# Moving layer-0 query-tile normalisation into the attention head loop, with the modulation and pool-mixing background work shifted one head later

A Trainium2 kernel in Tile, reviewed for correctness before it was run.

## The reference

~~~python
import jax, jax.numpy as jnp
from jax import lax
import numpy as np
D_MODEL = 1024
BATCH = 1
SEQ = 128
DEPTH = 2
DEC_BATCH = 1
DEC_SEQ = 1024
PAST_LEN = 128
GRID_W = 64
N_ADA = 6
D_FF = 4 * D_MODEL
EPS = 1e-6
NEG_INF = -1e30
Q_BLOCK = 128
ROPE_THETA = 10000.0
POOL_WIDTH = D_MODEL // 2
POOL_WINDOWS = (2, 4, 8, 16)
N_POOL_GROUPS = len(POOL_WINDOWS)
POOL_GROUP = POOL_WIDTH // N_POOL_GROUPS
MLA_HEADS = 8
MLA_NOPE = 64
MLA_ROPE = 32
MLA_QK = MLA_NOPE + MLA_ROPE
MLA_V = 64
Q_LORA = 256
KV_LORA = 128
SPLIT0 = (POOL_WIDTH, POOL_WIDTH + Q_LORA, POOL_WIDTH + Q_LORA + KV_LORA)
IN0_WIDTH = POOL_WIDTH + Q_LORA + KV_LORA + MLA_ROPE
OUT0_WIDTH = POOL_WIDTH + MLA_HEADS * MLA_V
NA_HEADS = 16
NA_HEAD_DIM = D_MODEL // NA_HEADS
NA_KH = 8
NA_KW = 16
kernel_name = "hybrid_pool_mla_natten_diffusion_step"
def rms_norm(x, w):
    xf = x.astype(jnp.float32)
    y = xf * lax.rsqrt(jnp.mean(xf * xf, axis=-1, keepdims=True) + EPS)
    return (y * w.astype(jnp.float32)).astype(x.dtype)
def ada_modulation(cond, w_ada, b_ada):
    m = jax.nn.silu(cond) @ w_ada + b_ada
    return jnp.split(m[:, None, :], N_ADA, axis=-1)
def modulate(x, norm_w, shift, scale):
    return rms_norm(x, norm_w) * (1 + scale) + shift
def channel_mixer(h, w1, w2):
    return jnp.square(jax.nn.relu(h @ w1)) @ w2
def axial_rope(x):
    S = x.shape[1]
    t = jnp.arange(S)
    half = x.shape[-1] // 2
    inv_freq = jnp.power(ROPE_THETA, -jnp.arange(0, half, 2, dtype=jnp.float32) / half)
    xf = x.astype(jnp.float32)
    def rotate(xa, pos):
        ang = pos.astype(jnp.float32)[:, None] * inv_freq[None, :]
        cos = jnp.cos(ang)[None, :, None, :]
        sin = jnp.sin(ang)[None, :, None, :]
        x1, x2 = xa[..., : half // 2], xa[..., half // 2:]
        return jnp.concatenate([x1 * cos - x2 * sin, x1 * sin + x2 * cos], axis=-1)
    y = jnp.concatenate([rotate(xf[..., :half], t // GRID_W), rotate(xf[..., half:], t % GRID_W)], axis=-1)
    return y.astype(x.dtype)
def blocked_attention(q, k, v, scale):
    B, S, H, Dq = q.shape
    nblk = S // Q_BLOCK
    qb = jnp.moveaxis(q.reshape(B, nblk, Q_BLOCK, H, Dq), 1, 0)
    def one_block(qblk):
        s = jnp.einsum('bqhd,bkhd->bhqk', qblk, k, preferred_element_type=jnp.float32) * scale
        p = jax.nn.softmax(s, axis=-1).astype(v.dtype)
        return jnp.einsum('bhqk,bkhd->bqhd', p, v)
    out = lax.map(one_block, qb)
    return jnp.moveaxis(out, 0, 1).reshape(B, S, H, v.shape[-1])
def pool_mixer(u, w_pool, pool_scale):
    B, S, _ = u.shape
    ug = u.astype(jnp.float32).reshape(B, S, N_POOL_GROUPS, POOL_GROUP)
    cs = jnp.concatenate([jnp.zeros((B, 1, N_POOL_GROUPS, POOL_GROUP), jnp.float32), jnp.cumsum(ug, axis=1)], axis=1)
    t = jnp.arange(S)
    outs = []
    for g, win in enumerate(POOL_WINDOWS):
        lo = jnp.clip(t - win // 2, 0, S)
        hi = jnp.clip(t - win // 2 + win, 0, S)
        csg = cs[:, :, g]
        mean = (csg[:, hi] - csg[:, lo]) / (hi - lo).astype(jnp.float32)[None, :, None]
        outs.append(mean - ug[:, :, g])
    pooled = jnp.stack(outs, axis=2)
    mixed = jnp.einsum('bsgc,gcd->bsgd', pooled, w_pool.astype(jnp.float32))
    return (mixed.reshape(B, S, POOL_WIDTH) * pool_scale.astype(jnp.float32)).astype(u.dtype)
def mla_split(h, w_in, q_lora_norm, kv_lora_norm, w_q_up, mla_q_norm):
    B, S, _ = h.shape
    a_in, q_lat, kv_lat, k_rope = jnp.split(h @ w_in, SPLIT0, axis=-1)
    q = (rms_norm(q_lat, q_lora_norm) @ w_q_up).reshape(B, S, MLA_HEADS, MLA_QK)
    q = rms_norm(q, mla_q_norm)
    ckv = rms_norm(kv_lat, kv_lora_norm)
    return a_in, q, ckv, k_rope
def mla_keys_values(ckv, k_rope, w_kv_up, mla_k_norm):
    B, L, _ = ckv.shape
    kv = (ckv @ w_kv_up).reshape(B, L, MLA_HEADS, MLA_NOPE + MLA_V)
    k_nope, v = kv[..., :MLA_NOPE], kv[..., MLA_NOPE:]
    k = jnp.concatenate([k_nope, jnp.broadcast_to(k_rope[:, :, None, :], (B, L, MLA_HEADS, MLA_ROPE))], axis=-1)
    return rms_norm(k, mla_k_norm), v
def rope_tail(x):
    return jnp.concatenate([x[..., :MLA_NOPE], axial_rope(x[..., MLA_NOPE:])], axis=-1)
def pool_mla_context(h, w_in, q_lora_norm, kv_lora_norm, w_q_up, w_kv_up, mla_q_norm, mla_k_norm,
                     w_pool, pool_scale, w_out):
    B, S, _ = h.shape
    a_in, q, ckv, k_rope = mla_split(h, w_in, q_lora_norm, kv_lora_norm, w_q_up, mla_q_norm)
    k, v = mla_keys_values(ckv, k_rope, w_kv_up, mla_k_norm)
    attn = blocked_attention(q, k, v, MLA_QK ** -0.5).reshape(B, S, MLA_HEADS * MLA_V)
    out = jnp.concatenate([pool_mixer(a_in, w_pool, pool_scale), attn], axis=-1) @ w_out
    return out, ckv, k_rope
def pool_mla_latent(h, ckv_ctx, krope_ctx, w_in, q_lora_norm, kv_lora_norm, w_q_up, w_kv_up, mla_q_norm,
                    mla_k_norm, w_pool, pool_scale, w_out):
    B, S, _ = h.shape
    a_in, q, ckv, k_rope = mla_split(h, w_in, q_lora_norm, kv_lora_norm, w_q_up, mla_q_norm)
    k_lat, v_lat = mla_keys_values(ckv, k_rope, w_kv_up, mla_k_norm)
    k_ctx, v_ctx = mla_keys_values(ckv_ctx, krope_ctx, w_kv_up, mla_k_norm)
    q = rope_tail(q)
    k = jnp.concatenate([rope_tail(k_lat), k_ctx], axis=1)
    v = jnp.concatenate([v_lat, v_ctx], axis=1)
    attn = blocked_attention(q, k, v, MLA_QK ** -0.5).reshape(B, S, MLA_HEADS * MLA_V)
    return jnp.concatenate([pool_mixer(a_in, w_pool, pool_scale), attn], axis=-1) @ w_out
def na_qkv(h, w_in, na_q_norm, na_k_norm):
    B, S, _ = h.shape
    q, k, v = jnp.split(h @ w_in, 3, axis=-1)
    shp = (B, S, NA_HEADS, NA_HEAD_DIM)
    return rms_norm(q.reshape(shp), na_q_norm), rms_norm(k.reshape(shp), na_k_norm), v.reshape(shp)
def neighbourhood_attention(q, k, v, k_ctx, v_ctx, rel_bias):
    B, S, H, D = q.shape
    rows = S // GRID_W
    kh = min(NA_KH, rows)
    kw = NA_KW
    scale = D ** -0.5
    qg = q.reshape(B, rows, GRID_W, H, D)
    kg = k.reshape(B, rows, GRID_W, H, D)
    vg = v.reshape(B, rows, GRID_W, H, D)
    qcol = jnp.arange(GRID_W)
    kcol = jnp.arange(GRID_W)
    col_start = jnp.clip(qcol - kw // 2, 0, GRID_W - kw)
    col_mask = (kcol[None, :] >= col_start[:, None]) & (kcol[None, :] < col_start[:, None] + kw)
    dc_idx = jnp.clip(kcol[None, :] - qcol[:, None] + NA_KW - 1, 0, 2 * NA_KW - 2)
    bias_cols = rel_bias.astype(jnp.float32)[:, :, dc_idx]
    def one_row(r):
        rs = jnp.clip(r - kh // 2, 0, rows - kh)
        kb = lax.dynamic_slice_in_dim(kg, rs, kh, axis=1)
        vb = lax.dynamic_slice_in_dim(vg, rs, kh, axis=1)
        qr = lax.dynamic_index_in_dim(qg, r, axis=1, keepdims=False)
        dr_idx = rs + jnp.arange(kh) - r + NA_KH - 1
        bias = jnp.take(bias_cols, dr_idx, axis=1)
        bias = jnp.where(col_mask[None, None], bias, NEG_INF).transpose(0, 2, 1, 3)
        s_loc = jnp.einsum('bqhd,bikhd->bhqik', qr, kb, preferred_element_type=jnp.float32) * scale + bias[None]
        s_ctx = jnp.einsum('bqhd,blhd->bhql', qr, k_ctx, preferred_element_type=jnp.float32) * scale
        s = jnp.concatenate([s_loc.reshape(B, H, GRID_W, kh * GRID_W), s_ctx], axis=-1)
        p = jax.nn.softmax(s, axis=-1).astype(v.dtype)
        p_loc = p[..., : kh * GRID_W].reshape(B, H, GRID_W, kh, GRID_W)
        p_ctx = p[..., kh * GRID_W:]
        return (jnp.einsum('bhqik,bikhd->bqhd', p_loc, vb)
                + jnp.einsum('bhql,blhd->bqhd', p_ctx, v_ctx))
    out = lax.map(one_row, jnp.arange(rows))
    return jnp.moveaxis(out, 0, 1).reshape(B, S, H, D)
def na_context(h, w_in, na_q_norm, na_k_norm, w_out):
    B, S, _ = h.shape
    q, k, v = na_qkv(h, w_in, na_q_norm, na_k_norm)
    attn = blocked_attention(q, k, v, NA_HEAD_DIM ** -0.5).reshape(B, S, D_MODEL)
    return attn @ w_out, k, v
def na_latent(h, k_ctx, v_ctx, w_in, na_q_norm, na_k_norm, rel_bias, w_out):
    B, S, _ = h.shape
    q, k, v = na_qkv(h, w_in, na_q_norm, na_k_norm)
    attn = neighbourhood_attention(q, k, v, k_ctx, v_ctx, rel_bias).reshape(B, S, D_MODEL)
    return attn @ w_out
def setup_inputs(seed: int = 0) -> dict:
    key = jax.random.key(seed)
    keys = jax.random.split(key, 48)
    counter = [0]
    def nk():
        counter[0] += 1
        return keys[counter[0] - 1]
    def nrm(shape, s=1.0):
        return s * jax.random.normal(nk(), shape, jnp.float32)
    def dense(shape, fan_in, s=1.0):
        return nrm(shape, s * fan_in ** -0.5)
    def gain(shape):
        return 1.0 + nrm(shape, 0.05)
    return {
        "x_prompt": nrm((BATCH, SEQ, D_MODEL)),
        "x_sample": nrm((DEC_BATCH, DEC_SEQ, D_MODEL)),
        "cache_l0_mla_ckv": nrm((DEC_BATCH, PAST_LEN, KV_LORA)),
        "cache_l0_mla_krope": nrm((DEC_BATCH, PAST_LEN, MLA_ROPE)),
        "cache_l1_na_k": nrm((DEC_BATCH, PAST_LEN, NA_HEADS, NA_HEAD_DIM)),
        "cache_l1_na_v": nrm((DEC_BATCH, PAST_LEN, NA_HEADS, NA_HEAD_DIM)),
        "c": nrm((DEC_BATCH, D_MODEL)),
        "c_ctx": nrm((D_MODEL,)),
        "w_ada_l0": dense((D_MODEL, N_ADA * D_MODEL), D_MODEL, 0.5),
        "b_ada_l0": nrm((N_ADA * D_MODEL,), 0.02),
        "norm_mix_l0": gain((D_MODEL,)),
        "norm_mlp_l0": gain((D_MODEL,)),
        "w_mlp1_l0": dense((D_MODEL, D_FF), D_MODEL),
        "w_mlp2_l0": dense((D_FF, D_MODEL), D_FF),
        "w_in_l0": dense((D_MODEL, IN0_WIDTH), D_MODEL),
        "q_lora_norm_l0": gain((Q_LORA,)),
        "kv_lora_norm_l0": gain((KV_LORA,)),
        "w_q_up_l0": dense((Q_LORA, MLA_HEADS * MLA_QK), Q_LORA),
        "w_kv_up_l0": dense((KV_LORA, MLA_HEADS * (MLA_NOPE + MLA_V)), KV_LORA),
        "mla_q_norm_l0": gain((MLA_QK,)),
        "mla_k_norm_l0": gain((MLA_QK,)),
        "w_pool_l0": dense((N_POOL_GROUPS, POOL_GROUP, POOL_GROUP), POOL_GROUP),
        "pool_scale_l0": gain((POOL_WIDTH,)),
        "w_out_l0": dense((OUT0_WIDTH, D_MODEL), OUT0_WIDTH),
        "w_ada_l1": dense((D_MODEL, N_ADA * D_MODEL), D_MODEL, 0.5),
        "b_ada_l1": nrm((N_ADA * D_MODEL,), 0.02),
        "norm_mix_l1": gain((D_MODEL,)),
        "norm_mlp_l1": gain((D_MODEL,)),
        "w_mlp1_l1": dense((D_MODEL, D_FF), D_MODEL),
        "w_mlp2_l1": dense((D_FF, D_MODEL), D_FF),
        "w_in_l1": dense((D_MODEL, 3 * D_MODEL), D_MODEL),
        "na_q_norm_l1": gain((NA_HEAD_DIM,)),
        "na_k_norm_l1": gain((NA_HEAD_DIM,)),
        "rel_bias_l1": nrm((NA_HEADS, 2 * NA_KH - 1, 2 * NA_KW - 1), 0.2),
        "w_out_l1": dense((D_MODEL, D_MODEL), D_MODEL),
    }
def reference(x_prompt, x_sample, cache_l0_mla_ckv, cache_l0_mla_krope, cache_l1_na_k, cache_l1_na_v, c, c_ctx,
              w_ada_l0, b_ada_l0, norm_mix_l0, norm_mlp_l0, w_mlp1_l0, w_mlp2_l0,
              w_in_l0, q_lora_norm_l0, kv_lora_norm_l0, w_q_up_l0, w_kv_up_l0, mla_q_norm_l0, mla_k_norm_l0,
              w_pool_l0, pool_scale_l0, w_out_l0,
              w_ada_l1, b_ada_l1, norm_mix_l1, norm_mlp_l1, w_mlp1_l1, w_mlp2_l1,
              w_in_l1, na_q_norm_l1, na_k_norm_l1, rel_bias_l1, w_out_l1):
    ada_w = (w_ada_l0, w_ada_l1)
    ada_b = (b_ada_l0, b_ada_l1)
    norm_mix = (norm_mix_l0, norm_mix_l1)
    norm_mlp = (norm_mlp_l0, norm_mlp_l1)
    mlp1 = (w_mlp1_l0, w_mlp1_l1)
    mlp2 = (w_mlp2_l0, w_mlp2_l1)
    p0 = (w_in_l0, q_lora_norm_l0, kv_lora_norm_l0, w_q_up_l0, w_kv_up_l0, mla_q_norm_l0, mla_k_norm_l0,
          w_pool_l0, pool_scale_l0, w_out_l0)
    xp = x_prompt
    xs = x_sample
    new_state = []
    for i in range(DEPTH):
        sh1_p, sc1_p, g1_p, sh2_p, sc2_p, g2_p = ada_modulation(c_ctx[None, :], ada_w[i], ada_b[i])
        sh1_s, sc1_s, g1_s, sh2_s, sc2_s, g2_s = ada_modulation(c, ada_w[i], ada_b[i])
        hp = modulate(xp, norm_mix[i], sh1_p, sc1_p)
        hs = modulate(xs, norm_mix[i], sh1_s, sc1_s)
        if i % 2 == 0:
            mp, ckv_new, krope_new = pool_mla_context(hp, *p0)
            ms = pool_mla_latent(hs, cache_l0_mla_ckv, cache_l0_mla_krope, *p0)
            new_state += [ckv_new, krope_new]
        else:
            mp, k_new, v_new = na_context(hp, w_in_l1, na_q_norm_l1, na_k_norm_l1, w_out_l1)
            ms = na_latent(hs, cache_l1_na_k, cache_l1_na_v, w_in_l1, na_q_norm_l1, na_k_norm_l1,
                           rel_bias_l1, w_out_l1)
            new_state += [k_new, v_new]
        xp = xp + g1_p * mp
        xs = xs + g1_s * ms
        xp = xp + g2_p * channel_mixer(modulate(xp, norm_mlp[i], sh2_p, sc2_p), mlp1[i], mlp2[i])
        xs = xs + g2_s * channel_mixer(modulate(xs, norm_mlp[i], sh2_s, sc2_s), mlp1[i], mlp2[i])
    y_prompt = xp
    y_sample = xs
    return (y_prompt, y_sample, *new_state)
_drawn_inputs = setup_inputs
def setup_inputs(seed=0):
    import zlib
    import numpy as np
    out = dict(_drawn_inputs(seed))
    spreads = {}
    factors = {'cache_l0_mla_ckv': 8.0,
     'cache_l0_mla_krope': 8.0,
     'cache_l1_na_k': 3.456,
     'cache_l1_na_v': 2.733,
     'q_lora_norm_l0': 8.0,
     'mla_q_norm_l0': 8.0,
     'mla_k_norm_l0': 8.0,
     'pool_scale_l0': 5.823,
     'norm_mlp_l1': 3.145,
     'na_q_norm_l1': 8.0,
     'rel_bias_l1': 8.0}
    for name, (base, spread) in spreads.items():
        noise = np.random.default_rng([zlib.crc32(name.encode()), seed]).standard_normal(out[name].shape)
        drawn = base * np.exp(spread * noise) if base else spread * noise
        out[name] = __import__('jax').numpy.asarray(drawn.astype(out[name].dtype))
    for name, factor in factors.items():
        out[name] = (out[name] * factor).astype(out[name].dtype)
    return out
~~~

## The kernel before

This version passed the check below.

Parts that the change does not touch are left out, as marked.

~~~python
from itertools import islice
from contextlib import ExitStack
import numpy as np
import concourse.bass as bass
import concourse.tile as tile
from concourse import mybir
from concourse._compat import with_exitstack
F32 = mybir.dt.float32
F32R = mybir.dt.float32r
AF = mybir.ActivationFunctionType
ALU = mybir.AluOpType
AX = mybir.AxisListType
PSUM = bass.MemoryType.PSUM
P = 128
D = 1024
KD = 8
SEQ = 128
NS = 1024
TOK = NS + SEQ
CH = 384
NCH = 3
HC = 288
EPS = 1e-6
FF = 4096
NSLOT = 36
NOSYNC = mybir.DependencyInfo(mybir.DependencyClass.NoSync, mybir.DependencyReason.DATA)
LAG = 4
EDGE, EDGE_POOL = (0, 1), (1, 2, 4, 5, 6, 7)
XS, PSH, OW, OA, OB = (11, 11, 12, 12, 13, 13, 14, 14), (14, 14, 15, 15), 10, 10, 6
NBG = 4
QBG = 1
NEARLY = 2
GRID = 64
ROWS = NS // GRID
ROPE_THETA = 10000.0
NA_SCALE = 0.125
NEG = -1e30
ORDER = np.arange(NS).reshape(ROWS, 8, 8).transpose(1, 0, 2).reshape(-1)
def chunk_parts(ch, w=CH):
    a, b = ch * w, (ch + 1) * w
    out = []
    if a < NS:
        out.append((a, min(b, NS), 0))
    if b > NS:
        out.append((max(a, NS), b, 1))
    return out
class Slots:
# ... lines 48 to 50 left out
    def alloc(self, name, dt=F32):
# ... lines 52 to 54 left out
        t = self.pool.tile([P, TOK], dt, tag=f"s{i}", name=f"{name}_{self.clock}")
# ... lines 56 to 66 left out
VEC = {}
# ... lines 68 to 73 left out
NVEC = _n
@with_exitstack
def hybrid_kernel(ctx: ExitStack, tc: tile.TileContext, I, O):
    nc = tc.nc
    cst = ctx.enter_context(tc.tile_pool(name="cst", bufs=1))
    wpool = ctx.enter_context(tc.tile_pool(name="wpool", bufs=1))
    spool = ctx.enter_context(tc.tile_pool(name="spool", bufs=1))
    tpool = ctx.enter_context(tc.tile_pool(name="tpool", bufs=5))
    psum = ctx.enter_context(tc.tile_pool(name="psum", bufs=1, space=PSUM))
    dpool = ctx.enter_context(tc.tile_pool(name="dpool", bufs=1, space=bass.MemoryType.DRAM))
    S = Slots(spool, NSLOT)
    nc.scalar.preload_act_table_set("natural_log_exp_and_others")
    def T(name, dt=F32):
        return tpool.tile([P, 512], dt, tag="t", name=name)
    def PS(name, tag="pa"):
        return psum.tile([P, 512], F32, tag=tag, name=name, bufs={"pa": 3, "pb": 3, "pc": 2}[tag])
    def DR(name, shape, dt=F32R):
        return dpool.tile(shape, dt, tag=name, name=name)
    def dma(out, in_, q=None):
        (q or nc.sync).dma_start(out.bitcast(F32) if out.dtype == F32R else out,
                                 in_.bitcast(F32) if in_.dtype == F32R else in_)
    def run(g):
        for _ in g:
            pass
    def chain(*gs):
        for g in gs:
            yield from g
    mxi = []
    def after(i, j):
        tc.add_manual_dep(i.ins, j.ins.name, NOSYNC, reason="order")
        return i
    def weave(*gs):
        gs = [[g, n, 0] for g, n in gs]
        while gs:
            g = min(gs, key=lambda e: (e[2] + 1) / e[1])
            g[2] += 1
            try:
                next(g[0])
            except StopIteration:
                gs.remove(g)
    vec = cst.tile([P, NVEC], F32, name="vec")
    ones = cst.tile([P, P], F32, name="ones")
    ident = cst.tile([P, P], F32, name="ident")
    sel8 = cst.tile([P, 6, 8], F32, name="sel8")
    sel8r = cst.tile([P, 6, 8], F32R, name="sel8r")
    ecnt = cst.tile([P, 4, 16], F32, name="ecnt")
    trash = cst.tile([P, D], mybir.dt.bfloat16, name="trash")
# ... lines 121 to 123 left out
    def W(tag, name=None):
        return wpool.tile([P, 1024], F32 if tag == "wr" else F32R, tag=tag, name=name or tag, bufs=3 if tag == "wr" else 4)
    def wsplit(src, e=0):
# ... lines 127 to 129 left out
        nc.scalar.copy(hi, r)
        (nc.gpsimd if e else nc.vector).tensor_sub(lo, r, hi)
        return hi, lo
    def wtile(w, n=8, width=P):
# ... lines 134 to 137 left out
    sil = cst.tile([P, 2 * KD], F32, name="sil")
    se, sl = cst.tile([P, 2 * KD], F32, name="se"), cst.tile([P, 2 * KD], F32, name="sl")
# ... lines 140 to 153 left out
    ada = [cst.tile([P, 48, 2], F32, name=f"ada{i}") for i in range(2)]
# ... lines 155 to 212 left out
    def norm_stats(x, ch, w=CH):
# ... lines 214 to 216 left out
        for k in range(KD):
            eng, t = (nc.vector, a) if k % 2 == 0 else (nc.gpsimd, b)
            if k < 2:
                nc.scalar.activation(t, x[k][:, cs], AF.Square)
# ... lines 221 to 288 left out
    NB = FF // 256
# ... lines 290 to 330 left out
    def operands(left, right):
        o = {}
        run(operand_gen(o, left, right))
        return o
    def mlp(x, ops, layer, tail):
        def wpair(j):
# ... lines 337 to 347 left out
            def split(i, c, src, *ps):
                h, l = hs[i][:, c], ls[i][:, c]
                nc.scalar.copy(h, src)
                (nc.gpsimd if j in EDGE and min(ps) in EDGE_POOL else nc.vector).tensor_sub(l, src, h)
                for n, p in enumerate(ps):
                    u = slice(n * 512, n * 512 + 512)
# ... lines 354 to 419 left out
        for grp in range(2):
            hid, done = [], 0
            for j in range(NB):
# ... lines 423 to 425 left out
                if grp == 1 and j == NB - 4:
                    background(10 ** 6)
                    tail(-2)
                hid.append(first(j, ops))
                if len(hid) == 3 and j < NB - 2:
                    second(grp, done, hid[:2])
# ... lines 432 to 454 left out
    stats = [norm_stats(x, 0)]
    run(ada_mat(1))
    run(ada_mat(0))
    ws = [wtile(wsplit(I["win0"][4 + g])) for g in range(4)]
    hh, hl = alloc_h()
# ... lines 460 to 476 left out
    aipv = aip[:, :576].rearrange("p (g t) -> p g t", g=4)
    nc.gpsimd.memset(aip, 0.0)
    for g in range(4):
        nc.gpsimd.memset(ain[g][:, 0:8], 0.0)
        nc.gpsimd.memset(ain[g][:, 8 + NS:16 + NS], 0.0)
    def by_block(nat):
        return nat.rearrange("p (r i c) -> p i r c", i=8, c=8)
# ... lines 484 to 495 left out
    silu_load()
    bg.append(ada_gen(0, range(16, 16 + 8 * NEARLY)))
    def window(a, b, c, g, n, e):
        w, L = 2 << g, n + 16
# ... lines 500 to 512 left out
    def pool_gen():
        for g in range(4):
# ... lines 515 to 517 left out
            pl = S.alloc("pooled")
            pooled.append(pl)
            for i in range(8):
                nc.vector.scalar_tensor_tensor(pl[:, i * P:i * P + P].rearrange("p (r c) -> p r c", c=8),
# ... lines 522 to 550 left out
    for m in (2, 3, 0, 1):
        w = wtile(wsplit(I["win0"][m]))
        for ch in range(NCH):
# ... lines 554 to 568 left out
            background(NBG)
    run(pg)
    dma(O["ckv"], rkv[:, NS:])
    dma(O["krope"], kraw[0:32, NS:])
    S.free(*hh, *hl, *rq, rkv)
    bcf = S.alloc("bcf")
    bcs = S.alloc("bcs", F32R)
    for o in (0, 32):
        dma(bcf[o:o + 8, :768], I["bc8"])
        nc.scalar.copy(bcs[o:o + 8, :768], bcf[o:o + 8, :768])
    bc8 = bcs[:, :768].rearrange("p (t f) -> p t f", t=6)
    S.free(bcf)
    rc, rs = S.alloc("rc"), S.alloc("rs")
# ... lines 582 to 625 left out
    nt = S.alloc("nt")
    rk8, rk8c = (S.alloc("rkh", F32R), S.alloc("rkl", F32R)), (bcs[:, 768:768 + P], bcs[:, 768 + P:1024])
    for ch in range(NCH + 1):
        cache = ch == NCH
# ... lines 630 to 643 left out
        nc.tensor.matmul(ps8, ones[0:32, 0:8], ksc if cache else ksq[0:32, cs], start=False, stop=True)
        head_rstd(ps8, 96, cs, nt, rk8c if cache else rk8)
    S.free(ksq)
    tq = [S.alloc(f"tq{t}") for t in range(6)]
    qrows = slice(32, 40)
    def query_chunk(ch):
# ... lines 650 to 653 left out
        for t in range(8):
# ... lines 655 to 668 left out
            yield
        head_rstd(ps8, 96, cs, nt, rk8, qrows)
    def key_tile(t, eng):
        raw = tk[t] if t < 4 else S.alloc("kro")
        for ch in range(NCH):
            ps = PS("ps_b", "pb")[:, :CH]
            bcast(ps, t, rk8, slice(ch * CH, ch * CH + CH))
            for a, b, i in chunk_parts(ch):
                o = pp[1][:, t * P:t * P + P] if i else raw[:, a:b]
# ... lines 678 to 691 left out
        yield
    def query_tile(t, eng):
        raw = tq[t]
        for ch in range(NCH):
            ps = PS("ps_b", "pb")[:, :CH]
            bcast(ps, t, rk8, slice(ch * CH, ch * CH + CH), qrows)
            for a, b, i in chunk_parts(ch):
                o = pp[0][:, t * P:t * P + P] if i else raw[:, a:b]
# ... lines 700 to 708 left out
    weave((chain(*[query_chunk(ch) for ch in range(NCH)]), 27),
          (chain(iter([None] * 7), *[key_tile(t, nc.gpsimd) for t in (4, 0, 1, 5, 2, 3)]), 38))
    S.free(*[t for p in qlat for t in p], rc, rs, nt, krr)
    for t in (4, 0):
        run(query_tile(t, nc.vector))
    vp = S.alloc("vp")
    vt0 = [[S.alloc(f"vt{q}{i}") for i in range(3)] for q in range(2)]
# ... lines 716 to 719 left out
    def value_gen():
        for q in v40:
            for t in q:
                nc.gpsimd.memset(t[:, :, 1], 1.0)
        for tt in range(10):
            ps = PS("ps_v")
# ... lines 726 to 772 left out
    def out_second(layer, acts):
# ... lines 774 to 784 left out
        for q in range(4):
            ws = [wout_chunk(layer, half, q) for half in range(2)]
            for mi in range(2):
                for ch in (2, 3):
                    out_tile(layer, 2 * q + mi, ch, [w for half in range(2) for w in ws[half][mi]], [a[1] for a in acts], 1)
                    n += 1
                    if n % 2 == 0:
                        next(og, None)
        run(og)
        for a in acts:
            S.free_ap(a[1][0])
        return ops
    def split_groups(o):
        a = []
        for g in range(2):
            t = S.alloc("oa", F32R)
            a.append((t[:, :2 * HC], t[:, 2 * HC:]))
            c = slice(g * 2 * HC, (g + 1) * 2 * HC)
            nc.vector.tensor_copy(t[:, :2 * HC], o[:, c])
            nc.vector.tensor_sub(t[:, 2 * HC:], o[:, c], t[:, :2 * HC])
        S.free(o)
        return a
    def out_group(layer, g, acts):
        for q in range(4):
            ws = [wout_chunk(layer, half, q) for half in range(2)]
            for mi in range(2):
                m = 2 * q + mi
                for c in range(2):
                    ch = 2 * g + c
                    ps = PS("ps_o", ("pa", "pc")[m % 2])[:, :HC]
                    mm3(ps, [w for half in range(2) for w in ws[half][mi]], acts, c * HC, c * HC + HC)
                    for a, b, i in chunk_parts(ch, HC):
                        nc.vector.scalar_tensor_tensor(x[m][:, a:b], ps[:, a - ch * HC:b - ch * HC],
                                                       adav(layer, 2, m, i), x[m][:, a:b], op0=ALU.mult, op1=ALU.add)
    def prompt_softmax(ps, nh, scale, w, o):
        st = w[:, 1024 + o // 8:1024 + o // 8 + 16]
        mx, den = st[:, 0:nh], st[:, 8:8 + nh]
        nc.vector.reduce_max(mx, ps[:, :nh * P].rearrange("p (h k) -> p h k", h=nh), axis=AX.X)
        nc.vector.tensor_scalar_mul(mx, mx, -scale)
        pe, pts = w[:, o:o + nh * P], w[:, 512 + o:512 + o + nh * P]
        for i in range(nh):
            nc.scalar.activation(pe[:, i * P:i * P + P], ps[:, i * P:i * P + P], AF.Exp, scale=scale,
                                 bias=mx[:, i:i + 1], accum_out=den[:, i:i + 1])
        nc.vector.reciprocal(den, den)
        p3 = pe.rearrange("p (h k) -> p h k", h=nh)
        nc.vector.tensor_mul(p3, p3, den.unsqueeze(2).to_broadcast([P, nh, P]))
        yield
        pt = PS("ps_t")
        for i in range(nh):
            nc.tensor.transpose(pt[:, i * P:i * P + P], pe[:, i * P:i * P + P], ident)
        nc.scalar.copy(pts, pt[:, :nh * P])
        yield
    oat = S.alloc("oat")
    def context_gen0():
        ctxqk = []
        for i in range(2):
            d = DR(f"ctxqk{i}", [P, 6, P], F32)
            dma(d, pp[i][:, :768].rearrange("p (t c) -> p t c", t=6))
            S.free(pp[i])
            t = S.alloc("ctxqk")[:, :1024].rearrange("p (h c) -> p h c", h=8)
            for a in range(2):
                dma(t[0:64].rearrange("p (t a) c -> p t a c", a=2)[:, :, a, :], d[64 * a:64 * a + 64, 0:4, :])
            for a in range(4):
                dma(t[64:96].rearrange("p (r i) c -> p r i c", i=4)[:, :, a, :], d[32 * a:32 * a + 32, 4:6, :])
            ctxqk.append(t)
        yield
        w = S.alloc("ctxw")
        for r in range(2):
            ps = PS("ps_s")
            for i in range(4):
                h = 4 * r + i
                nc.tensor.matmul(ps[:, i * P:i * P + P], ctxqk[0][0:96, h], ctxqk[1][0:96, h], start=True, stop=True)
            yield from prompt_softmax(ps, 4, 96 ** -0.5, w, 0)
            pts = w[:, 512:1024]
            po = PS("ps_po")
            for i in range(4):
                h = 4 * r + i
                nc.tensor.matmul(po[64 * (h % 2):64 * (h % 2) + 64, (i // 2) * P:(i // 2) * P + P],
                                 vp[:, 64 * h:64 * h + 64], pts[:, i * P:i * P + P], start=True, stop=True)
            nc.scalar.copy(oat[:, r * 256:r * 256 + 256], po[:, :256])
            yield
        S.free(vp, w)
        for t in ctxqk:
            S.free_ap(t)
    onest = S.alloc("ones")
    nc.gpsimd.memset(onest[0:1], 1.0)
    onesr = DR("onesr", [1, TOK])
    dma(onesr, onest[0:1].bitcast(F32R))
    S.free(onest)
    mrow = [DR(f"mrow{i}", [8, P]) for i in range(2)]
    scale0 = 96 ** -0.5
    def load_qk(h):
        qh, kh = S.alloc("qh", F32R), S.alloc("kh", F32R)
        n0, r0 = 64 * (h % 2), 32 * (h % 4)
        dma(qh[0:64, :NS], qd_n[0][h // 2, n0:n0 + 64, :])
        dma(qh[64:96, :NS], qd_r[0][h // 4, r0:r0 + 32, :])
        dma(kh[0:64, :], kd_n[0][h // 2, n0:n0 + 64, :])
        dma(kh[64:96, :], kd_r[0][h // 4, r0:r0 + 32, :])
        dma(kh[96:97, :], onesr)
        return qh, kh
    def load_rest(h):
        ql, kl = S.alloc("ql", F32R), S.alloc("kl", F32R)
        n0, r0 = 64 * (h % 2), 32 * (h % 4)
        dma(ql[0:64, :NS], qd_n[1][h // 2, n0:n0 + 64, :])
        dma(ql[64:96, :NS], qd_r[1][h // 4, r0:r0 + 32, :])
        dma(kl[0:64, :], kd_n[1][h // 2, n0:n0 + 64, :])
        dma(kl[64:96, :], kd_r[1][h // 4, r0:r0 + 32, :])
        return ql, kl
    def place_values(o, src):
        o4 = o.rearrange("p (g e f) -> p g e f", e=3, f=64)
        nc.gpsimd.memset(o4[:, :, 1], 1.0)
        nc.scalar.copy(o4[:, :, 0:3:2], src.rearrange("p (g e f) -> p g e f", e=2, f=64))
    def load_pv(vd, h, v):
        o = 192 * (h // 2) + 64 * (h % 2)
        dma(v.rearrange("p (t f) -> p t f", t=9), vd[:, :, o:o + P].rearrange("t p f -> p t f"))
    def finish_values(par, half, po, opair, den, last, store=None):
        qs = slice(half * 512, half * 512 + 512)
        nc.vector.tensor_copy(opair[par:par + 64, qs], po[par:par + 64])
        nc.scalar.copy(den[par:par + 64, qs], po[64 - par:128 - par])
        def divide():
            recip_pair(opair, den)
            if store is not None:
                dma(store, opair[:, :NS], nc.gpsimd)
                S.free(opair)
        if last:
            deferred.append(divide)
    def put_max(st, row, dst, d):
        m = st[:, 32:40]
        if len(row.shape) > 2:
            nc.vector.reduce_max(m, row, axis=AX.X, negate=True)
        else:
            nc.vector.tensor_scalar_mul(m, row, -1.0)
        pt = PS("ps_mt", "pb")[0:8, 0:P]
        nc.tensor.transpose(pt, m, ident)
        r = cst.tile([P, P], F32R, tag="row", name="row")
        nc.scalar.copy(r[0:8, 0:P], pt)
        dma(d, r[0:8, 0:P], nc.gpsimd)
        if dst is not None:
            dma(dst, d.rearrange("a b -> (a b)").unsqueeze(0), nc.gpsimd)
    def max_units(h, qk):
        qh, kh = qk
        st = cst.tile([P, 64], F32, tag="stat", name="stat", bufs=2)
        part = st[:, 0:24].rearrange("p (a b) -> p a b", a=8)
        for qt in range(8):
            for ch in range(NCH):
                ps = PS("ps_m", "pb")[:, :CH]
                mxi.append(nc.tensor.matmul(ps, qh[0:96, qt * P:qt * P + P], kh[0:96, ch * CH:ch * CH + CH], start=True, stop=True))
                nc.vector.reduce_max(part[:, qt, ch:ch + 1], ps, axis=AX.X)
                yield
        put_max(st, part, qh[96:97, :NS], mrow[h % 2])
        yield
    def recip_pair(opair, den):
        y = S.alloc("ry")
        c = slice(0, NS)
        nc.scalar.activation(y[:, c], den[:, c], AF.Ln)
        nc.scalar.activation(y[:, c], y[:, c], AF.Exp, scale=-1.0)
        nc.gpsimd.tensor_mul(den[:, c], den[:, c], y[:, c])
        nc.vector.scalar_tensor_tensor(den[:, c], den[:, c], 2.0, y[:, c], op0=ALU.subtract, op1=ALU.mult)
        nc.vector.scalar_tensor_tensor(opair[:, c], opair[:, c], -1.0, den[:, c], op0=ALU.mult, op1=ALU.mult)
        S.free(y, den)
    deferred = []
    def later(n=1):
        for _ in range(n):
            if deferred:
                deferred.pop(0)()
    def attend_units(h, qk, rest, opair, den):
        (qh, kh), (ql, kl) = qk, rest
        held = None
        for half in range(2):
            qs = slice(half * 512, half * 512 + 512)
            po = PS("ps_pv", "pc")
            for kt in range(9):
                if held is None:
                    held, n = S.alloc("p"), 0
                u = slice(512 * n, 512 * n + 512)
                ks = slice(kt * P, kt * P + P)
                ps = PS("ps_st")
                st = nc.tensor.matmul(ps, kl[0:96, ks], qh[0:96, qs], start=True, stop=False)
                if len(mxi) >= LAG:
                    after(st, mxi[-LAG])
                nc.tensor.matmul(ps, kh[0:96, ks], ql[0:96, qs], start=False, stop=False)
                nc.tensor.matmul(ps, kh[0:97, ks], qh[0:97, qs], start=False, stop=True)
                p_ = held[:, u]
                nc.scalar.activation(p_, ps, AF.Exp, scale=scale0)
                nc.tensor.matmul(po, head_values0(kt, h), p_, start=kt == 0, stop=kt == 8)
                n += 1
                if n == 2:
                    S.free(held)
                    held = None
                if kt == 6:
                    later()
                if kt in (1, 4, 7):
                    background()
                yield
            finish_values(64 * (h % 2), half, po, opair, den, half and h % 2)
        yield
    background(10 ** 6)
    S.free(*silu)
    qks = {0: load_qk(0), 1: load_qk(1)}
    for t in (1, 5, 2, 3):
        run(query_tile(t, nc.gpsimd))
    S.free(*rk8, bcs)
    rest = load_rest(0)
    weave((max_units(0, qks[0]), 25), (value_gen(), 10))
    ctx0, mix = context_gen0(), mix_gen()
    opairs = []
    for h in range(8):
        if h % 2 == 0:
            op, den = S.alloc(f"o{h}"), S.alloc("den")
            opairs.append(op)
        if h == 1:
            silu_load()
            bg.append(chain(ada_gen(0, range(16 + 8 * NEARLY, 48)), free_silu()))
        gs = [(attend_units(h, qks[h], rest, op, den), 19)]
        if h < 7:
            nrest = load_rest(h + 1)
        if h < 6:
            qks[h + 2] = load_qk(h + 2)
            m = max_units(h + 2, qks[h + 2])
            gs.append((m, 27) if h else (chain(max_units(1, qks[1]), m), 52))
        if h in (0, 1):
            gs.append(((ctx0, 8), (mix, 14))[h])
        weave(*gs)
        S.free(*qks[h], *rest)
        rest = nrest
        if h % 4 == 3:
            S.free(*vt0[h // 4])
    later(2)
    for i, op in enumerate(opairs):
        nc.vector.tensor_copy(op[:, NS:], oat[:, i * P:i * P + P])
    S.free(oat)
    x = [S.alloc(f"x{k}") for k in range(KD)]
    for k in range(KD):
        dma(x[k], I["xT"][k])
    acts = [split_groups(o) for o in pooled]
    background(10 ** 6)
    acts += [split_groups(o) for o in opairs]
    out_group(0, 0, [a[0] for a in acts])
    for a in acts:
        S.free_ap(a[0][0])
    st = [norm_stats(x, ch, HC) for ch in range(2)]
    ops = operands(*[quad_apply(x, ch, 0, st[ch]) for ch in range(2)])
    out_group(0, 1, [a[1] for a in acts])
    for a in acts:
        S.free_ap(a[1][0])
    xd = DR("xd", [KD, P, TOK], F32)
    raws = []
    st, h = {}, []
    def tail0(ch):
        if ch in (-3, -1):
            silu_load()
            bg.append(chain(ada_gen(1, range(16) if ch == -3 else range(16, 24)), free_silu()))
            return
        if ch == -2:
            for c in range(2):
                st[c] = norm_stats(x, c, HC)
            return
        if ch == 0:
            raws.append([S.alloc("nr") for _ in range(4)])
            h.extend(alloc_h())
        if ch > 1:
            st[ch] = norm_stats(x, ch, HC)
        norm_apply(x, *h, ch, 1, 0, st[ch], HC)
    mlp(x, ops, 0, tail0)
    hh, hl = h
    for k in range(KD):
        dma(xd[k], x[k])
    S.free(*x)
    hs = list(zip(hh, hl))
    qd = [DR(f"qd1{i}", [8, P, NS]) for i in range(2)]
    kd = [DR(f"kd1{i}", [8, P, TOK]) for i in range(2)]
    nc.vector.tensor_scalar_mul(V("naq"), V("naq"), NA_SCALE)
    bcf = S.alloc("bcf")
    bcs = S.alloc("bcs", F32R)
    for o in (0, 32):
        dma(bcf[o:o + 8, :768], I["bc8"])
        nc.scalar.copy(bcs[o:o + 8, :768], bcf[o:o + 8, :768])
    bc8 = bcs[:, :768].rearrange("p (t f) -> p t f", t=6)
    S.free(bcf)
    pq, pk, pv = S.alloc("pq"), S.alloc("pk"), S.alloc("pv")
    r = S.alloc("ctx")
    dma(r[:, :D], I["k_cache"])
    hi, lo = S.alloc("ctxh", F32R), S.alloc("ctxl", F32R)
    nc.scalar.copy(hi[:, :D], r[:, :D])
    nc.vector.tensor_sub(lo[:, :D], r[:, :D], hi[:, :D])
    for t, d in ((hi, kd[0]), (lo, kd[1])):
        dma(d[:, :, :P].rearrange("a p c -> p a c"), t[:, :D].rearrange("p (a c) -> p a c", a=8))
    S.free(r, hi, lo)
    raws.append([S.alloc("nr") for _ in range(4)])
    nts, fhs = [S.alloc("nt") for _ in range(2)], [S.alloc("fh", F32R) for _ in range(2)]
    r8 = S.alloc("r8h", F32R), S.alloc("r8l", F32R)
    def norm_group(g, raw, rows, pairs):
        for ch in range(NCH):
            cs = slice(ch * CH, ch * CH + CH)
            ps8 = PS("ps8", "pb")[0:8, :CH]
            for t in range(4):
                square_sum(ps8, t, raw[t][:, cs], t == 0, t == 3)
            head_rstd(ps8, 64, cs, nts[(NCH * g + ch) % 2], r8, rows)
            yield
        for ch in range(NCH):
            for t in range(4):
                wn = "naq" if t < 2 else "nak"
                pp_ = pq if t < 2 else pk
                ps = PS("ps_b", "pb")[:, :CH]
                bcast(ps, t, r8, slice(ch * CH, ch * CH + CH), rows)
                for a, b, i in chunk_parts(ch):
                    o = pp_[:, pairs[t] * P:pairs[t] * P + P] if i else raw[t][:, a:b]
                    nc.vector.scalar_tensor_tensor(o, raw[t][:, a:b], V(wn), ps[:, a - ch * CH:b - ch * CH],
                                                   op0=ALU.mult, op1=ALU.mult)
            yield
        for t in range(4):
            hi, lo = fhs[t % 2], raw[t].bitcast(F32R)
            nc.scalar.copy(hi[:, :NS], raw[t][:, :NS])
            nc.vector.tensor_sub(lo[:, :NS], raw[t][:, :NS], hi[:, :NS])
            dst, o = (qd, 0) if t < 2 else (kd, P)
            dma(dst[0][pairs[t], :, o:o + NS], hi[:, :NS])
            dma(dst[1][pairs[t], :, o:o + NS], lo[:, :NS])
            yield
    vt = []
    def value_gen1():
        for qt in range(4):
            ws = [wsplit(I["wv1"][qt, i]) for i in range(2)]
            fs = slice(qt * 256, qt * 256 + 256)
            vt.append([S.alloc(f"vt{qt}{i}") for i in range(3)])
            v4 = [t.rearrange("p (a e f) -> p a e f", e=3, f=64) for t in vt[qt]]
            for t in v4:
                nc.gpsimd.memset(t[:, :, 1], 1.0)
            for i in range(2):
                dma(v4[2][:, 4 + i, 0:3:2], I["v_cache"][:, qt * 256 + i * P:qt * 256 + i * P + P].rearrange("p (e f) -> p e f", f=64))
            for tt in range(9):
                ck = slice(tt * P, tt * P + P)
                ps = PS("ps_v1")[:, :256]
                for k in range(KD):
                    wh, wl = (w[:, (k % 4) * 256:(k % 4) * 256 + 256] for w in ws[k // 4])
                    nc.tensor.matmul(ps, hh[k][:, ck], wl, start=k == 0, stop=False)
                    nc.tensor.matmul(ps, hl[k][:, ck], wh, start=False, stop=False)
                    nc.tensor.matmul(ps, hh[k][:, ck], wh, start=False, stop=k == KD - 1)
                if tt == 8:
                    nc.scalar.copy(pv[:, fs], ps)
                else:
                    nc.scalar.copy(v4[tt // 3][:, tt % 3 * 2:tt % 3 * 2 + 2, 0:3:2], ps.rearrange("p (g e f) -> p g e f", e=2, f=64))
                yield
    silu_load()
    bg.append(chain(ada_gen(1, range(24, 48), True), free_silu()))
    for g in range(4):
        raw, rows = raws[g % 2], slice(32 * (g % 2), 32 * (g % 2) + 8)
        pairs = (2 * g, 2 * g + 1, 2 * g, 2 * g + 1)
        order = [(t, ch) for t in range(4) for ch in range(NCH)]
        if g == 0:
            order.sort(key=lambda e: e[1])
        ws = {}
        for t, ch in order:
            if t not in ws:
                ws[t] = wtile(wsplit(I["win1"][t // 2 * 8 + pairs[t]], 1))
            c0 = ch * CH
            ps = PS("ps_n1")[:, :CH]
            mm3(ps, ws[t], hs, c0, c0 + CH)
            nc.scalar.copy(raw[t][:, c0:c0 + CH], ps)
            background(QBG)
        norm = norm_group(g, raw, rows, pairs)
        if g < 3:
            run(norm)
        else:
            vg = value_gen1()
            weave((norm, 10), (islice(vg, 9), 9))
        if g == 2:
            S.free(*raw)
    background(10 ** 6)
    S.free(bcs, *nts, *fhs, *r8, *raws[1])
    def load_na(h):
        kk, qq, ta = S.alloc("kk", F32R), S.alloc("qq", F32R), W("wr", "ta") if h == 1 else S.alloc("ta")
        p, n0 = h // 2, 64 * (h % 2)
        rows = slice(n0, n0 + 64)
        dma(kk[0:64], kd[0][p, rows])
        dma(qq[0:64, :NS], qd[0][p, rows])
        dma(ta[:, :1024], I["bias_q"][h])
        dma(kk[64:128], kd[1][p, rows])
        dma(qq[64:128, :NS], qd[0][p, rows])
        return kk, qq, ta
    def load_na_rest(h):
        k2, q2, tb = S.alloc("k2", F32R), W("wh", "q2"), W("wl", "tb").bitcast(F32)
        p, n0 = h // 2, 64 * (h % 2)
        rows = slice(n0, n0 + 64)
        dma(k2[0:64], kd[0][p, rows])
        dma(k2[64:65], onesr)
        dma(q2[0:64, :NS], qd[1][p, rows])
        dma(tb[:, :640], I["bias_k"][h])
        return k2, q2, tb
    def load_row(h, q2):
        dma(q2[64:65, :NS], mrow1[h].rearrange("a b -> (a b)").unsqueeze(0), nc.gpsimd)
    def head_values(t, h):
        o = t % 3 * 384 + h % 4 // 2 * 192 + h % 2 * 64
        return vt[h // 4][t // 3][:, o:o + P]
    mrow1 = [DR(f"mrow1{i}", [8, P]) for i in range(16)]
    od = DR("od", [8, P, TOK], F32)
    def na_max(h, tl):
        kk, qq, ta = tl
        st = cst.tile([P, 64], F32, tag="stat", name="stat", bufs=2)
        part = st[:, 0:8]
        for b in range(8):
            ps = PS("ps_m", "pb")
            qs = qq[0:64, b * P:b * P + P]
            nxt = kk[0:64].rearrange("p (a k) -> p a k", k=P)[:, 0:min(b + 2, 8) + 1:min(b + 2, 8)]
            nc.tensor.matmul(ps[:, 0:256], qs, kk[0:64, b * P:b * P + 256], start=True, stop=True)
            nc.tensor.matmul(ps[:, 256:512].rearrange("p (a k) -> p a k", k=P), qs, nxt, start=True, stop=True)
            o, c0, c1 = (512, 128, 512) if b == 0 else (512, 0, 384) if b == 7 else (0, 0, 512)
            nc.vector.tensor_tensor_reduce(trash[:, c0:c1], ps[:, c0:c1], ta[:, o + c0:o + c1], op0=ALU.add, op1=ALU.max,
                                           scale=1.0, scalar=-3e38, accum_out=part[:, b:b + 1])
            if b % 2:
                yield
        put_max(st, part, None, mrow1[h])
        if h != 1:
# ... lines 1197 to 1203 left out
    def na_units(h, tl, rest, opair, den):
# ... lines 1205 to 1244 left out
        for half, blocks in ((0, (0,)), (None, (1, 2)), (1, (3,)), (None, (4, 5)), (None, (6, 7))):
            jobs = []
            if half is not None:
                ctx_scores(half)
                jobs.append(lambda half=half: ctx_values(half))
            held, n = S.alloc("p"), 0
            for i in blocks:
                p_ = held[:, n:n + block(i)[2]]
                block_scores(i, p_)
                jobs.append(lambda i=i, p_=p_: block_values(i, p_))
                n += block(i)[2]
            nc.scalar.activation(held[:, :n], held[:, :n], AF.Exp)
            jobs.append(lambda held=held: S.free(held))
            if 7 in blocks and h % 4 == 3:
                jobs.append(lambda: S.free(*vt[h // 4]))
            flush()
            pend.extend(jobs)
# ... lines 1262 to 1270 left out
    def context_gen1():
        for g in range(4):
            w = S.alloc("ctxw")
            for par in range(2):
                ps = PS("ps_s")
                rows = slice(64 * par, 64 * par + 64)
                for i in range(2):
                    c = slice((2 * g + i) * P, (2 * g + i) * P + P)
                    nc.tensor.matmul(ps[:, i * P:i * P + P], pq[rows, c], pk[rows, c], start=True, stop=True)
                yield from prompt_softmax(ps, 2, 1.0, w, 256 * par)
            po = PS("ps_po")
            for i in range(2):
# ... lines 1283 to 1295 left out
    for h in range(16):
        if h % 2 == 0:
            op, den = S.alloc(f"no{h}"), S.alloc("den")
            opairs.append(op)
        gs = [(na_units(h, tls[h], rests[h], op, den), 5)]
        for far in (False, True):
            if h + 1 + far < 16 and h + 1 + far not in rests and (not far or len(S.freed) >= 8):
# ... lines 1303 to 1307 left out
        if h < 14:
            gs.append((na_max(h + 2, tls[h + 2]), 5))
        if h < 7:
            gs.append((islice(ctx1, 6), 4))
        if h == 14:
            dma(op[:, NS:], od[7][:, NS:])
        for k in range(KD):
            if XS[k] == h:
                x.append(S.alloc(f"x{k}"))
                dma(x[k], xd[k])
        for p in range(4):
            if PSH[p] == h:
                pairs.append(S.alloc("op"))
                dma(pairs[p], od[p])
        if h == 15:
            acts = [split_groups(o) for o in pairs]
            of = out_first(1, [a[0] for a in acts])
            gs.append((chain(iter([None] * OW), islice(of, OA)), OW + OA))
        weave(*gs)
        S.free(*tls[h][:2], rests[h][0])
    flush()
    run(islice(of, OB))
    later(2)
    pairs = [S.alloc("op") for _ in range(3)]
    for p in range(3):
        dma(pairs[p], od[4 + p])
    run(of)
    for a in acts:
        S.free_ap(a[0][0])
# ... lines 1337 to 1347 left out
def layout(a):
# ... lines 1349 to 1389 left out
    for n, v in (("qn", qn), ("kn", kn)):
        put(n + "_nope", np.tile(v[:64], 2)[:, None])
        put(n + "_rope", np.tile(v[64:], 4)[:, None])
        put(n + "_swap", np.tile(v[64:][swap], 4)[:, None])
# ... lines 1394 to 1396 left out
    put("naq", np.tile(np.asarray(a["na_q_norm_l1"]), 2)[:, None])
    put("nak", np.tile(np.asarray(a["na_k_norm_l1"]), 2)[:, None])
    r["ckv_cache"] = np.ascontiguousarray(np.asarray(a["cache_l0_mla_ckv"])[0].T)
    r["krope_cache"] = np.tile(np.asarray(a["cache_l0_mla_krope"])[0].T, (4, 1))
# ... lines 1401 to 1413 left out
    r["rope_c"] = np.tile(rc, (4, 1)).astype(np.float32)
    r["rope_s"] = np.tile(rs, (4, 1)).astype(np.float32)
# ... lines 1416 to 1438 left out
    r["ecnt"] = np.tile(e.astype(np.float32)[None], (P, 1, 1))
    return r
OUTS = {"y": (KD, P, TOK), "ckv": (P, SEQ), "krope": (32, SEQ), "k": (P, D), "v": (SEQ, D)}
def kernel(**inputs):
    import concourse.bacc as bacc
    from concourse.bass_utils import run_bass_kernel_spmd
    arrays = layout({k: np.asarray(v) for k, v in inputs.items()})
    nc = bacc.Bacc("TRN2", target_bir_lowering=False, num_devices=1, dynamic_dma_scratch_size=1024)
    I, O = {}, {}
    for k, v in arrays.items():
        I[k] = nc.dram_tensor(f"in_{k}", v.shape, mybir.dt.from_np(v.dtype), kind="ExternalInput").ap()
    for k, s in OUTS.items():
        O[k] = nc.dram_tensor(f"out_{k}", s, F32, kind="ExternalOutput").ap()
# ... lines 1452 to 1464 left out
~~~

## The change

Only query tiles 4, 0 and 1 are needed before heads 0 to 3 can start, so tiles 5, 2 and 3 need not hold up the start of attention. The change turns them into a generator, `late_queries`, woven into head 1 beside the attention and max units, so that GpSimd and VectorE work hides under TensorE work. The pool mixer and the silu/modulation background move to head 2. This offsets the longer life of `rk8`, `bcs` and the raw query tiles in the slot pool.

~~~diff
--- before.py
+++ after.py
@@ -980,20 +980,23 @@
         yield
     background(10 ** 6)
     S.free(*silu)
     qks = {0: load_qk(0), 1: load_qk(1)}
-    for t in (1, 5, 2, 3):
-        run(query_tile(t, nc.gpsimd))
-    S.free(*rk8, bcs)
+    run(query_tile(1, nc.gpsimd))
+    def late_queries():
+        for t in (5, 2, 3):
+            yield from query_tile(t, nc.gpsimd)
+        S.free(*rk8, bcs)
+        yield
     rest = load_rest(0)
     weave((max_units(0, qks[0]), 25), (value_gen(), 10))
     ctx0, mix = context_gen0(), mix_gen()
     opairs = []
     for h in range(8):
         if h % 2 == 0:
             op, den = S.alloc(f"o{h}"), S.alloc("den")
             opairs.append(op)
-        if h == 1:
+        if h == 2:
             silu_load()
             bg.append(chain(ada_gen(0, range(16 + 8 * NEARLY, 48)), free_silu()))
         gs = [(attend_units(h, qks[h], rest, op, den), 19)]
         if h < 7:
@@ -1001,10 +1004,10 @@
         if h < 6:
             qks[h + 2] = load_qk(h + 2)
             m = max_units(h + 2, qks[h + 2])
             gs.append((m, 27) if h else (chain(max_units(1, qks[1]), m), 52))
-        if h in (0, 1):
-            gs.append(((ctx0, 8), (mix, 14))[h])
+        if h < 3:
+            gs.append(((ctx0, 8), (late_queries(), 13), (mix, 14))[h])
         weave(*gs)
         S.free(*qks[h], *rest)
         rest = nrest
         if h % 4 == 3:
~~~

## The check

The check is the build for the chip, then a run in the instruction-level simulator with its race detector on. The run must end, and the outputs must be finite and agree with the reference within bounds. The ways it can end:

A. it passes
B. a data race: two accesses to the same memory (SBUF, PSUM or DRAM) that nothing orders, a PSUM bank conflict among them
C. a semaphore race: a wait that different increments can meet, or an increment or clear that is not ordered with a wait and can change what the wait sees
D. deadlock or hang: instructions wait on each other for ever, whether the build finds the cycle, the simulator stops, or the run times out
E. NaN or inf turns up in an output or on the way
F. wrong values: finite, but they differ from the reference by more than the check allows
G. a read of memory that was never written or still holds another tile's data, or an access out of bounds
H. the build refuses the kernel: no space, an operand or instruction that the hardware rules do not allow, or a check of the builder such as low-precision accumulation
I. the chip stops the program with an error

## The review, before the run

**Latent query path through DRAM.** `load_qk(h)` reads `qd_n[0][h // 2]` and `qd_r[0][h // 4]`.
- Heads 0 and 1 need tiles 0 and 4. Heads 2 and 3 need tiles 1 and 4. All three tiles are traced before the loop.
- `load_qk(4)` runs at h = 2 and needs tiles 2 and 5. `load_qk(6)` runs at h = 4 and needs tile 3.
- `weave` runs every generator to its end, so all of `late_queries` is traced within h = 1. `load_rest(4)` comes at h = 3. This path is safe.

**Generator state.** `rk8` and `bcs` are freed after the last late tile. `bcs` is rebound only in layer 1, after the loop. Safe.

**mix and modulation at h = 2.** `background(10 ** 6)` before `out_group` still drains the queue. The pooled tiles are consumed only after the loop. Safe.

**Slot budget.** A rough count at h = 0:
- `vp` 1, `vt0` 6, `pooled` 4, `oat` 1, `pp` 2, late `tq` 3, `rk8` and `bcs` 3.
- `qks` 6, `rest` and `nrest` 4, `op` and `den` 2, one `p`.

That is about 33 of 36. `ctxw` adds one, and `ctxqk` replaces `pp`. It is tight but appears to fit.

**The prompt half of the queries (least trust).** `query_tile` has a second output: `o = pp[0][:, t * P:t * P + P] if i else raw[:, a:b]`. For chunk 2 (tokens 768 to 1151) the prompt part goes to `pp[0]`.

The consumer is `context_gen0`. Its first step runs `dma(d, pp[i][:, :768]...)` and then `S.free(pp[i])`. The new tuple `((ctx0, 8), (late_queries(), 13), (mix, 14))[h]` puts `ctx0` at h = 0 and `late_queries` at h = 1. So the DMA covers columns 256:512 (tiles 2, 3) and 640:768 (tile 5) before anything writes them. Tile tracks dependencies in traced order, so the read cannot wait for the later writes. The writes only become write-after-read on the DMA.

Prompt heads 4 to 7 therefore read bytes of `pp[0]` that this tile never wrote. If the program reached the simulator, that read would be refused or yield NaN.

**Slot reuse of `pp[0]`, which can stop the build first.**
- `S.free(pp[0])` returns its slot at h = 0, yet `late_queries` still writes the tile at h = 1. Tile's release of `pp[0]` depends on all its accessors, including those late writes.
- Only a handful of slots are free. Between the free and the late writes come `ctxqk` twice, `ctxw`, about eight `p` tiles, and `load_rest(2)` plus `load_qk(3)` with four more. Some new tile X almost certainly takes that slot during head 0.
- X's first write waits for the late `pp[0]` writes. If X is a `p`, the exp and then the ordered `po` accumulation stop. If X is `ctxw`, the context chain holds `pa` banks, and `ps_st` behind it in the same tag stops. Either way head 0 does not finish.
- The tiles of `load_qk(3)` take slots freed by head 0 or the context chain, so their loads stall and `max_units(3)` cannot run.
- The late writes need `PS("ps_b", "pb")`. `max_units(3)` takes `pb` tiles earlier in code order, since 1/27 comes before 1/13 in `weave`. Tiles of one tag are first written in that order, so `ps_b` waits behind the stalled `ps_m`.

The cycle is X → `pp[0]` release → late query writes → `ps_b` → `ps_m` of head 3 → `load_qk(3)` slots → head 0 → X. A cycle over slots is found at build, before the simulator sees the uninitialised read.

**What is uncertain.** The body of `Slots.alloc` is not shown. If the slot stayed unused until the late writes, or the wait chain happened to be open, the first failure would be the unwritten read. The old order, with all query tiles before `ctx0`, had neither problem.

Chances: A 2%, B 2%, C 1%, D 60%, E 5%, F 3%, G 21%, H 6%, I 0%.

Forecast: D

## The result

The version deadlocked.

~~~text
DeadlockException: Deadlock detected!
Tile wada_353_2980 (needed by I-3080, InstDMACopy from kernel.py::93) is waiting for a slot of tag 's23' of pool 'spool' (bufs=1); all of that tag's slots are held by bcs_179_1407.
Tile wada_352_2979 (needed by I-2981, InstDMACopy from kernel.py::93) is waiting for a slot of tag 's13' of pool 'spool' (bufs=1); all of that tag's slots are held by rkl_198_1464.
Tile silu1_343_2927 (needed by I-2929, InstDMACopy from kernel.py::93) is waiting for a slot of tag 's18' of pool 'spool' (bufs=1); all of that tag's slots are held by tq2_202_1627.
Tile kh_305_2661 (needed by I-2664, InstDMACopy from kernel.py::93) is waiting for a slot of tag 's17' of pool 'spool' (bufs=1); all of that tag's slots are held by vp_240_2092.
Tile wh_4401 (needed by I-4403, InstTensorCopy from kernel.py::130) is waiting for a slot of tag 'wh' (without tag= or offset=, a tile's tag is its name) of pool 'wpool' (bufs=4); all of that tag's slots are held by wh_2957, wh_4279, wh_4285, wh_4395.
Tile ph_359_3029 (needed by I-3031, InstTensorCopy from kernel.py::748) is waiting for a slot of tag 's20' of pool 'spool' (bufs=1); all of that tag's slots are held by ql_267_2289.
Tile wr_4625 (needed by I-4626, InstDMACopy from kernel.py::93) is waiting for a slot of tag 'wr' (without tag= or offset=, a tile's tag is its name) of pool 'wpool' (bufs=3); all of that tag's slots are held by wr_4399, wr_4509, wr_4515.
Tile p_280_2401 (needed by I-2406, InstActivation from kernel.py::968) is waiting for a slot of tag 's31' of pool 'spool' (bufs=1); all of that tag's slots are held by pp0_189_1436.
Tile ps_s_2524 (needed by I-2525, InstMatmult from kernel.py::856) is waiting for a slot of tag 'pa' of pool 'psum' (bufs=3); all of that tag's slots are held by ps_st_2402, ps_st_2417, ps_st_2512.
If the tiles on a line above must be live at the same time, raise bufs= for their tag or give some of them another tag.
  line 1455, in kernel: with tile.TileContext(nc, schedule_with_timeline_sim=True) as tc:
~~~

## The repair

A later version passed the same check. Against the failing version:

~~~diff
--- before.py
+++ after.py
@@ -1000,19 +1000,19 @@
             bg.append(chain(ada_gen(0, range(16 + 8 * NEARLY, 48)), free_silu()))
         gs = [(attend_units(h, qks[h], rest, op, den), 19)]
         if h < 7:
             nrest = load_rest(h + 1)
         if h < 6:
             qks[h + 2] = load_qk(h + 2)
             m = max_units(h + 2, qks[h + 2])
             gs.append((m, 27) if h else (chain(max_units(1, qks[1]), m), 52))
         if h < 3:
-            gs.append(((ctx0, 8), (late_queries(), 13), (mix, 14))[h])
+            gs.append(((late_queries(), 13), (ctx0, 8), (mix, 14))[h])
         weave(*gs)
         S.free(*qks[h], *rest)
         rest = nrest
         if h % 4 == 3:
             S.free(*vt0[h // 4])
     later(2)
     for i, op in enumerate(opairs):
         nc.vector.tensor_copy(op[:, NS:], oat[:, i * P:i * P + P])
     S.free(oat)
~~~

## Why

**The fault.** Two lines disagree about the order in which `pp[0]` is used.
- `gs.append(((ctx0, 8), (late_queries(), 13), (mix, 14))[h])` traces `ctx0` in head 0 and `late_queries` in head 1.
- The first step of `context_gen0` copies `pp[0]` to DRAM and calls `S.free(pp[i])`.
- `query_tile` for tiles 5, 2 and 3 still writes `pp[0][:, t * P:t * P + P]`, now after that free in code order.

`S.free` only lets the kernel's allocator name the slot again. Tile releases the old tile after all its accessors, and the late writes are among them.

**The cycle, each holder and waiter placed in code order.**
1. `pp0_189_1436` comes first and `p_280_2401` second, both on 's31'. In head 0's `weave`, `ctx0`'s first step (1/8) follows two attend steps (1/19, 2/19), so a later `p` could be given the freed slot. The exp I-2406 (line 968) cannot write it until `pp0` is released. That needs the writes of head 1, later in the code than the waiter.
2. `ps_st_2402` precedes `ps_s_2524` in 'pa'. `ps_st_2402` is the score bank that the stuck exp must read. With all three 'pa' slots held by `ps_st` tiles, the `context_gen0` matmul I-2525 (line 856) cannot start.
3. `vp_240_2092` precedes `kh_305_2661` on 's17'. `vp` is last read by the `po` matmuls of `context_gen0` and freed at its end, and those reads need the stuck `ps_s`, so its release waits on step 2. `kh_305` lies after that free and before `silu1_343`. That tile took the slot of `tq2_202`, so it belongs to the `silu_load()` of h = 2. The `kh` allocated between the two is `load_qk(3)` in head 1.
4. Without that `kh`, `max_units(3)` cannot write its first `ps_m`. In head 1's `weave`, 1/27 and 2/27 come before 1/13, so two `ps_m` tiles of tag 'pb' precede the first `ps_b` of `late_queries`. Tiles of one tag are first written in code order, so the late writes wait. That closes the loop to step 1.

Step 4 is not in the message; it follows from the code. The waits on `tq2_202`, `rkl_198` and `bcs_179` agree with it: the late queries had not finished. The other lines are later work queued behind.

**A second fault, hidden.** The DMA of `pp[0][:, :768]` was traced before tiles 2, 3 and 5 wrote columns 256:512 and 640:768. Even without the cycle it would have read those columns unwritten (not run). Freeing `pp[0]` later would therefore not have been enough (not run).

**The repair.** Its one line swaps the entries: `late_queries` in head 0, `ctx0` in head 1. Every write of `pp[0]` now precedes the DMA and the free, so the slot's next owner waits only on earlier code, and the DMA reads written data. This cures both faults. The move of `silu_load()` to h = 2, `mix` at h = 2 and the early `query_tile(1, nc.gpsimd)` all remain in the passing version, so they are not at fault.

**Not settled.** The message does not say what kept `ps_st_2512` from being released, nor how `S.alloc` picked 's31'.

## On a chip

The build stopped, so this version never reached a chip; the Trainium skill's "Debugging Trainium Hangs" lists an unsatisfiable set of waits as a cause of hangs, so the same waits would be expected to hang there. Had the slots happened not to close the cycle, the code says the prompt's heads 4 to 7 would have been computed from stale bytes of `pp[0]`; no run shows that.

## The review in hindsight

The review was right. The deciding step was to notice that `query_tile` has a second output, `pp[0]`, and to compare its new place with `S.free(pp[i])` in `context_gen0`. The chain it then wrote, "X → `pp[0]` release → late query writes → `ps_b` → `ps_m` of head 3 → `load_qk(3)` slots → head 0 → X", agrees with the printed waits: X is `p_280`, and the `load_qk(3)` slot is the one `vp` held.

One link was drawn too narrowly. It said "If X is a `p`, the exp and then the ordered `po` accumulation stop" and kept the 'pa' blockage for the `ctxw` case. The tool shows both together: with X a `p`, the `ps_st` banks fill 'pa', `ps_s` of the context chain waits behind them, and so `vp` stays held. `PS` gives 'pa' as the default tag to both names, which showed this before any run.

The slot count, with "`ctxqk` replaces `pp`", took the free at its word and would have passed the change by itself; the following paragraphs supplied what such a count leaves out.

## What to carry to other kernels

When work is moved later in trace order, list every tile it writes, second outputs included, and check that no reader or free of those tiles is now traced ahead of it. Counting free slots does not reveal this: the next owner of a slot freed too early waits on code that comes after it, and any shared tag on the way back can close a cycle. Where such a cycle stops the build, look also for a read of unwritten data that the same reordering may make, since a fix of the slots alone could leave it.
